# A change to a kernel

A Trainium2 kernel in Tile. Each change is traced through the code before it is run; then its result is given, and at the end why.

## The inputs

From the reference program:

~~~python
D_MODEL = 2048
BATCH = 1
SEQ = 512
DEPTH = 2
HEAD_DIM = 128
N_HEADS_A = D_MODEL // HEAD_DIM
N_KV_A = 4
ROT_DIM = HEAD_DIM // 4
IDX_HEADS = 16
IDX_DIM = 64
IDX_ROT = IDX_DIM // 4
TOPK_MAX = 256
N_HEADS_B = D_MODEL // HEAD_DIM
N_KV_B = 4
BLOCK_Q = 128
PLE_DIM = 256
ROPE_THETA = 500000.0
LN_EPS = 1e-5
N_A_LAYERS = DEPTH // 2
N_B_LAYERS = DEPTH - N_A_LAYERS
ALPHA = (2.0 * DEPTH) ** 0.25
BETA = (8.0 * DEPTH) ** -0.25
WIDTH_A = N_HEADS_A * HEAD_DIM
KVW_A = N_KV_A * HEAD_DIM
SPLITS_A = tuple(int(c) for c in np.cumsum([WIDTH_A, KVW_A, KVW_A, WIDTH_A, IDX_HEADS * IDX_DIM, IDX_DIM]))
COLS_A = WIDTH_A + 2 * KVW_A + WIDTH_A + IDX_HEADS * IDX_DIM + IDX_DIM + IDX_HEADS
WIDTH_B = N_HEADS_B * HEAD_DIM
KVW_B = N_KV_B * HEAD_DIM
kernel_name = "yoco_dsa_stickbreaking_deepnorm_ple"
_drawn_inputs = setup_inputs
def setup_inputs(seed: int = 0) -> dict:
    key = jax.random.key(seed)
    ks = jax.random.split(key, 12)
    nrm = jax.random.normal
    x = nrm(ks[0], (BATCH, SEQ, D_MODEL), jnp.float32)
    p = nrm(ks[1], (DEPTH, BATCH, SEQ, PLE_DIM), jnp.float32)
    positions = jnp.broadcast_to(jnp.arange(SEQ, dtype=jnp.int32)[None, :], (BATCH, SEQ))
    w_in_a = nrm(ks[2], (N_A_LAYERS, D_MODEL, COLS_A), jnp.float32) * D_MODEL ** -0.5
    w_o_a = nrm(ks[3], (N_A_LAYERS, WIDTH_A, D_MODEL), jnp.float32) * (WIDTH_A ** -0.5 * BETA)
    w_kv_b = nrm(ks[4], (D_MODEL, 2 * KVW_B), jnp.float32) * D_MODEL ** -0.5
    w_in_b = nrm(ks[5], (N_B_LAYERS, D_MODEL, 2 * WIDTH_B), jnp.float32) * D_MODEL ** -0.5
    w_o_b = nrm(ks[6], (N_B_LAYERS, WIDTH_B, D_MODEL), jnp.float32) * (WIDTH_B ** -0.5 * BETA)
    ln_g = 1.0 + 0.02 * nrm(ks[7], (DEPTH, D_MODEL), jnp.float32)
    ln_b = 0.02 * nrm(ks[8], (DEPTH, D_MODEL), jnp.float32)
    w_ple = nrm(ks[9], (DEPTH, PLE_DIM, D_MODEL), jnp.float32) * PLE_DIM ** -0.5
    w_ple_gate = nrm(ks[10], (DEPTH, D_MODEL, D_MODEL), jnp.float32) * D_MODEL ** -0.5
    return {"x": x, "p": p, "positions": positions, "w_in_a": w_in_a, "w_o_a": w_o_a,
            "w_kv_b": w_kv_b, "w_in_b": w_in_b, "w_o_b": w_o_b, "ln_g": ln_g, "ln_b": ln_b,
            "w_ple": w_ple, "w_ple_gate": w_ple_gate}
def setup_inputs(seed=0):
    import zlib
    import numpy as np
    out = dict(_drawn_inputs(seed))
    spreads = {}
    factors = {}
    for name, (base, spread) in spreads.items():
        noise = np.random.default_rng([zlib.crc32(name.encode()), seed]).standard_normal(out[name].shape)
        drawn = base * np.exp(spread * noise) if base else spread * noise
        out[name] = __import__('jax').numpy.asarray(drawn.astype(out[name].dtype))
    for name, factor in factors.items():
        out[name] = (out[name] * factor).astype(out[name].dtype)
    return out
~~~

## The kernel

This version passes the check below. Parts that the changes do not touch are left out, as marked.

~~~python
import math
from collections import deque
from contextlib import ExitStack
import concourse.bass as bass
import concourse.tile as tile
from concourse import mybir
from concourse._compat import with_exitstack
from concourse.masks import make_identity
F32 = mybir.dt.float32
F32R = mybir.dt.float32r
I32 = mybir.dt.int32
AF = mybir.ActivationFunctionType
ALU = mybir.AluOpType
PSUM = bass.MemoryType.PSUM
DRAM = bass.MemoryType.DRAM
T = 512
H = T // 2
D = 2048
NK = D // 128
NSEL = 128
ALPHA = 4.0 ** 0.25
HSCALE = 128.0 ** -0.5
FILL = -3.0e38
GONE = -3.4e38
MASK = -1.0e30
C_Q, C_K, C_V, C_G, C_IQ, C_IK = 0, 2048, 2560, 3072, 5120, 6144
HALF_SWAP_16 = [i ^ 16 for i in range(32)]
HALF_SWAP_8 = [i ^ 8 if i < 16 else i for i in range(32)]
def _split_bits(value, bits):
    m, e = math.frexp(value)
    return math.ldexp(math.floor(m * (1 << bits)), e - bits)
TWO_PI_PARTS = []
_rest = 2.0 * math.pi
for _ in range(3):
# ... lines 35 to 37 left out
def run(gen):
    for _ in gen:
        pass
def steps(gen, n):
    for _ in range(n):
        next(gen, None)
def interleave(main, n_main, fill, n_fill, lead=0):
    steps(fill, lead)
    done = 0
    for i, _ in enumerate(main, 1):
        steps(fill, n_fill * i // n_main - done)
        done = n_fill * i // n_main
    run(fill)
def merge(*gens):
    gens = list(gens)
    while gens:
        for g in list(gens):
            if next(g, gens) is gens:
                gens.remove(g)
            else:
                yield
# ... lines 59 to 75 left out
):
# ... lines 77 to 79 left out
    class Paced:
        def __init__(self, engine):
            self.engine_ = engine
        def __getattr__(self, name):
            method = getattr(self.engine_, name)
            if not callable(method):
                return method
            def call(*args, **kw):
                ins = method(*args, **kw)
                if pinned[0]:
                    tc.keep_in_program_order(ins)
                return ins
            return call
    act, dve, pool = (Paced(e) for e in (nc.scalar, nc.vector, nc.gpsimd))
    pool = nc.gpsimd
    top = ctx.enter_context(tc.tile_pool(name="top", bufs=1))
    dram = ctx.enter_context(tc.tile_pool(name="dram", bufs=1, space=DRAM))
    psum = ctx.enter_context(tc.tile_pool(name="psum", bufs=1, space=PSUM))
    ctx.enter_context(tc.manual_schedule(engines={nc.tensor.engine}))
    def bank(i, name="ps"):
        return psum.tile([128, 512], F32, name=name, tag=f"bank{i}")
    def split(hi, lo, src, eng=dve):
        act.activation(hi, src, AF.Copy)
        eng.tensor_tensor(lo, src, hi.bitcast(F32), ALU.subtract)
    def mm3(out, a, b, start, stop):
        pe.matmul(out, a[0], b[0], start=start, stop=False)
        pe.matmul(out, a[0], b[1], start=False, stop=False)
        pe.matmul(out, a[1], b[0], start=False, stop=stop)
    ident = top.tile([128, 128], F32, name="ident")
    make_identity(nc, ident)
    lnc = top.tile([128, 2, 2, NK], F32, name="lnc")
    neg = top.tile([128, 128], F32R, name="neg")
    tri = top.tile([128, 128], F32R, name="tri")
    XH = [top.tile([128, T], F32R, name=f"xh{k}") for k in range(NK)]
    XL = [top.tile([128, T], F32R, name=f"xl{k}") for k in range(NK)]
    F = [top.tile([128, 4, T], F32, name=f"f{c}") for c in range(4)]
    def fblock(n):
        return F[n // 4][:, n % 4]
    zeros = XL[15][:, :128]
    dve.memset(fblock(0)[:, :128], 0.0)
    dve.tensor_copy(zeros, fblock(0)[:, :128])
    spun = bank(7, "spun")
    for _ in range(11):
        pe.matmul(spun[:, :128], zeros, zeros, start=True, stop=True)
    def plain(kb):
        return XH[kb], XL[kb]
    units = []
    def add_job(src, c0, n=512, nk=NK, strassen=False):
        if n <= 128:
            units.extend((src.rearrange("(k p) n -> p k n", p=128)[:, k : k + 8, c0 : c0 + n],) for k in (0, 8))
            return
        step = nk // 2
        for k in range(step):
            a, b = (k, k + step) if strassen else (2 * k, 2 * k + 1)
            units.append((src, a, b, c0, n))
    raws = deque()
    halves = []
    sent = [0]
    def next_raw():
        while sent[0] < len(units) and len(raws) < 3:
            raw = top.tile([128, 2, 512], F32, name="raw", tag="raw", bufs=3)
            unit = units[sent[0]]
            if len(unit) == 1:
                _, k, n = unit[0].shape
            else:
                k, n = 2, unit[-1]
            raw = raw.rearrange("p a n -> p (a n)")[:, : k * n].rearrange("p (k n) -> p k n", k=k)
            if len(unit) == 1:
                nc.sync.dma_start(raw, unit[0])
            else:
                src, a, b, c0, n = unit
                rows = src.rearrange("(k p) n -> p k n", p=128)
                step = b - a
                if sent[0] < 2:
                    for i, cut in enumerate(((0, H if sent[0] else NSEL, T), (0, T))):
                        for lo, hi in zip(cut, cut[1:]):
                            halves.append((raw[:, i, lo:hi], rows[:, a + i * step, c0 + lo : c0 + hi]))
                    if len(halves) == 6:
                        for n in (1, 3, 4, 2, 5, 0):
                            nc.sync.dma_start(*halves[n])
                else:
                    nc.sync.dma_start(raw, rows[:, a : b + 1 : step, c0 : c0 + n])
            raws.append(raw)
            sent[0] += 1
        return raws.popleft()
    class Ahead:
        def __init__(self, items, n):
            self.items, self.n, self.waiting = items, n, deque()
        def prime(self):
            while len(self.waiting) < self.n:
                it = next(self.items, None)
                if it is None:
                    break
                self.waiting.append(it)
            return self
        def __next__(self):
            self.prime()
            it = next(self.items, None)
            if it is not None:
                self.waiting.append(it)
            return self.waiting.popleft()
    def weight_parts():
        return tuple(top.tile([128, 512], F32R, name=n, tag=n, bufs=3) for n in ("wh", "wl"))
    def plain_items(jobs):
        for n, nk in jobs:
            if n <= 128:
                for k in range(0, nk, 4):
# ... lines 187 to 190 left out
                    split(*four, raw[:, k % 8 : k % 8 + 4])
                    yield from zip(*([w[:, a] for a in range(4)] for w in four))
                continue
            for _ in range(nk // 2):
                raw = next_raw()
                for a in range(2):
                    wh, wl = weight_parts()
                    split(wh[:, :n], wl[:, :n], raw[:, a])
                    yield wh, wl
    def first_items():
        for k2 in range(NK // 2):
            x = next_raw()
            if k2:
                for a in range(2):
                    split(*plain(2 * k2 + a), x[:, a])
            if k2 == 2:
                for small, src in ((posi, pos.broadcast_to([128, T])), (rc, rope_c), (lnc, ln_c)):
                    tc.keep_in_program_order(nc.sync.dma_start(small, src))
            for c in range(2):
                raw = next_raw()
                if k2 == 0 and c:
                    split(*(part[:, :NSEL] for part in plain(0)), x[:, 0, :NSEL])
                for a in range(2):
                    wh, wl = weight_parts()
                    if k2 == c == 0:
                        cuts = ((NSEL, T), (0, H), (H, T)) if a == 0 else ((0, T),) * 2
                        for n, (lo, hi) in enumerate(cuts):
                            parts, src = (plain(a), x) if n == 0 else ((wh, wl), raw)
                            hp, lp = (part[:, lo:hi] for part in parts)
                            if n == 0:
                                dve.tensor_copy(hp, src[:, a, lo:hi])
                            else:
                                act.activation(hp, src[:, a, lo:hi], AF.Copy)
                            dve.tensor_tensor(lp, src[:, a, lo:hi], hp.bitcast(F32), ALU.subtract)
                    else:
                        split(wh, wl, raw[:, a])
                    yield wh, wl
    def plain_stream(*jobs):
        return Ahead(plain_items(jobs), 2)
    def gemm_w(items, get, banks, n=512, order=range(NK)):
        for i, kb in enumerate(order):
            wh, wl = next(items)
            x = get(kb)
            for j, out in enumerate(banks):
                a, b = j * 128, min(n, (j + 1) * 128)
                mm3(out[: b - a], (wh[:, a:b], wl[:, a:b]), x, i == 0, i == len(order) - 1)
                yield
    PAIRED = [(c, k) for k in range(4) for c in (0, 1)] + [(c, k) for c in (0, 1) for k in range(4, 8)]
    def gemm_two(items, get, two):
        for c, k2 in PAIRED:
            for kb in (2 * k2, 2 * k2 + 1):
                wh, wl = next(items)
                for j, out in enumerate(two[c]):
                    a, b = j * 128, (j + 1) * 128
                    mm3(out, (wh[:, a:b], wl[:, a:b]), get(kb), kb == 0, kb == NK - 1)
                    yield
    def gemm_x(items, get, banks):
        for kb in range(NK):
            w = next(items)
            xh, xl = get(kb)
            for t, out in enumerate(banks):
                s = slice(t * 128, (t + 1) * 128)
                mm3(out, (xh[:, s], xl[:, s]), w, kb == 0, kb == NK - 1)
                yield
    bg = deque()
    def paced(fn, *args):
        pinned[0] = True
        fn(*args)
        pinned[0] = False
    def one():
        paced(bg.popleft())
    def pumped(gen, every=1):
        for i, _ in enumerate(gen):
            if bg and i % every == 0:
                one()
            yield
    def drain():
        while bg:
            one()
    def strassen_items(widths, wp):
        units = [n for n in widths for _ in range(NK // 2)]
        def prepare(n):
            raw = next_raw()
            rows = n // 256
            q = raw.rearrange("p a (b n) -> p (a b) n", b=2)
            two = [q[:, i].rearrange("p (j c) -> p j c", j=rows) for i in range(4)]
            st = wp.tile([128, 4 * H], F32, name="st", tag="st", bufs=2)[:, : 2 * n]
            st = st.rearrange("p (j i c) -> p j i c", j=rows, i=4)
            dve.tensor_tensor(st[:, :, 0], two[0], two[2], ALU.add)
            dve.tensor_tensor(st[:, :, 2], two[1], two[0], ALU.subtract)
            return q, two, st
        ready = prepare(units[0])
        for u, n in enumerate(units, 1):
            q, two, st = ready
            s1, s2, s3, s4 = (st[:, :, i] for i in range(4))
            dve.tensor_tensor(s2, s1, two[1], ALU.subtract)
            dve.tensor_tensor(s4, two[3], s2, ALU.subtract)
            rows = n // 256
            for j in range(rows):
                wh = top.tile([128, 512], F32R, name="wh", tag="wh", bufs=3)
                wl = top.tile([128, 512], F32R, name="wl", tag="wl", bufs=3)
                sh = wp.tile([128, 4, 128], F32R, name="sh", tag="sh", bufs=3)
                sl = wp.tile([128, 4, 128], F32R, name="sl", tag="sl", bufs=3)
                qh, ql = (w.rearrange("p (b c) -> p b c", b=4)[:, 0:3] for w in (wh, wl))
                split(qh, ql, q[:, 1:4, j * 128 : (j + 1) * 128])
                split(sh, sl, st[:, j])
                if j == rows - 1 and u < len(units):
                    ready = prepare(units[u])
                yield [(qh[:, i], ql[:, i]) for i in range(3)] + [(sh[:, i], sl[:, i]) for i in range(4)]
    def strassen_stream(widths, wp):
        return Ahead(strassen_items(widths, wp), 2)
    def product_banks(first):
        return [bank((first + i) % 8, f"m{i}").rearrange("p (j t) -> p j t", j=2) for i in range(7)]
    def gemm_s(items, C3, M):
        rows = M[0].shape[1]
        for k in range(NK // 2):
            b11, t1 = ((XH[k][:, s], XL[k][:, s]) for s in (slice(0, H), slice(H, T)))
            b21, b22 = ((XH[k + 8][:, s], XL[k + 8][:, s]) for s in (slice(0, H), slice(H, T)))
            t2, t3, t4 = ((C3[k][0][:, i], C3[k][1][:, i]) for i in range(3))
            for j in range(rows):
                pinned[0] = k == j == 0
                a11, a22, a12, s1, s2, s3, s4 = next(items)
                pinned[0] = False
                terms = ((a11, b11), (a12, b21), (s2, t2), (s3, t3), (s1, t1), (s4, b22), (a22, t4))
                for i, (a, b) in enumerate(terms):
                    first, final = (j == 0, j == 1) if rows == 2 else (i % 2 == 0, i % 2 == 1 or i == 6)
                    mm3(M[i][:, j], a, b, k == 0 and first, k == NK // 2 - 1 and final)
                    yield
    def quarter(x, i, j0=0, rows=2):
        j = j0 + rows * (i % 2 == 0)
        t = H * (i in (1, 2))
        return x[:, j : j + rows, t : t + H]
    def combine(wp, M, dst):
        m1, m2, m6, m7, m5, m3, m4 = M
        u = wp.tile([128, 2, H], F32, name="u", tag="u", bufs=1)[:, : m1.shape[1]]
        c11, c22, c12, c21 = (dst(i) for i in range(4))
        pinned[0] = True
        act.activation(u, m1, AF.Copy)
        act.activation(c21, m7, AF.Copy)
        act.activation(c12, m5, AF.Copy)
        dve.tensor_tensor(c11, m2, u, ALU.add)
        dve.tensor_tensor(u, m6, u, ALU.add)
        pinned[0] = False
        def onto(c):
            dve.tensor_tensor(c, c, u, ALU.add)
        def rest():
            dve.tensor_tensor(c22, c12, c21, ALU.add)
            dve.tensor_tensor(c12, m3, c12, ALU.add)
            dve.tensor_tensor(c21, c21, m4, ALU.subtract)
        paced(rest)
        return [lambda c=c: onto(c) for c in (c12, c21, c22)]
    def build_plain(k):
        for n in (k, k + 8):
            split(*plain(n), fblock(n))
    def stream_sums(k, tf, t1, C3):
        x0, x1 = fblock(k), fblock(k + 8)
        b21, b22 = x1[:, 0:H], x1[:, H:T]
        def sums():
            dve.tensor_tensor(t1, x0[:, H:T], x0[:, 0:H], ALU.subtract)
            dve.tensor_tensor(tf[:, 1], b22, x0[:, H:T], ALU.subtract)
            dve.tensor_tensor(tf[:, 0], b22, t1, ALU.subtract)
            dve.tensor_tensor(tf[:, 2], tf[:, 0], b21, ALU.subtract)
        return [sums, lambda: split(*C3[k], tf)]
    def turn_first(k, t1):
        split(XH[k][:, H:T], XL[k][:, H:T], t1)
    def first_chunk(gemm, TF, T1, C3, stream):
# ... lines 357 to 374 left out
    def c3_tiles(wp, ks):
        return [tuple(wp.tile([128, 3, H], F32R, name=f"c3{s}{k}") for s in "hl") for k in ks]
    PAIRS = [n for k in range(8) for n in (k, k + 8)]
# ... lines 378 to 387 left out
    PARTS = [512, 512, 512, 256, 256]
    LAST_PARTS = [512, 512, 512, 256, 128, 128]
    def add_parts(src, parts, first=0):
        for i, n in enumerate(parts):
            if i >= first:
                add_job(src, sum(parts[:i]), n)
    def add_finish(layer, w_o):
        add_parts(w_o, PARTS)
        add_job(pT[layer], 0, nk=2)
        for c in range(4):
            add_job(w_ple[layer], c * 512, nk=2)
        units.extend((w_ple_gate[layer], 2 * k, 2 * k + 1, c * 512, 512) for c, k in PAIRED)
        add_parts(w_ple_gate[layer], LAST_PARTS if layer else PARTS, 2)
# ... lines 401 to 405 left out
    x2 = dram.tile([D, T], F32, name="x2")
# ... lines 407 to 415 left out
    def rope_tables(wk, Ct, St, inv, sgn, posf):
        ang = wk.tile([128, T], F32, name="ang", tag="ang", bufs=2)
        kk = wk.tile([128, T], F32, name="kk", tag="kk", bufs=2)
# ... lines 419 to 430 left out
        return [
            lambda: dve.tensor_scalar(ang, posf, inv, None, ALU.mult),
            lambda: dve.tensor_scalar(kk, ang, 1.0 / (2.0 * math.pi), None, ALU.mult),
            lambda: dve.tensor_scalar(kk, kk, magic, None, ALU.add),
            lambda: dve.tensor_scalar(kk, kk, -magic, None, ALU.add),
            *reduce,
            *last,
        ]
    spin = [0]
    def spare(name, first=4):
        spin[0] = (spin[0] + 1) % 3
        return bank(first + spin[0], name)
    def mm_banks(name):
        return [bank(j, name) for j in range(4)]
    ss = tc.tile_pool
    pa_ = ExitStack()
    pa = pa_.enter_context(ss(name="pa", bufs=1))
    am = [pa.tile([128, 128 * (i + 1)], F32, name=f"am{i}") for i in range(4)]
    pq_ = ExitStack()
    pq = pq_.enter_context(ss(name="pq", bufs=1))
    Cq = pq.tile([128, T], F32, name="Cq")
    Sq = pq.tile([128, T], F32, name="Sq")
    def all_items():
        yield from first_items()
        yield from plain_items([(80, NK), *[(512, NK)] * 10])
    items = Ahead(all_items(), 2)
    pi_ = ExitStack()
    ip = pi_.enter_context(ss(name="pi", bufs=1, side="right"))
    Ci = ip.tile([128, T], F32, name="Ci")
    Si = ip.tile([128, T], F32, name="Si")
    B1 = ip.tile([128, T], F32R, name="B1")
    B2 = ip.tile([128, T], F32R, name="B2")
    iws = ip.tile([128, 3, 16], F32, name="iws")
    stacks = {}
    rc = ip.tile([128, 4], F32, name="rc")
    posi = ip.tile([128, T], I32, name="posi")
    posf = ip.tile([128, T], F32, name="posf")
    LATE = T - NSEL
    late = slice(NSEL, T)
    def index_piece(c, j, rw):
        sa = ip.tile([128, LATE], F32R, name=f"sa{c}{j}")
        sb = ip.tile([128, LATE], F32R, name=f"sb{c}{j}")
        stacks[8 * c + 2 * j], stacks[8 * c + 2 * j + 1] = sa, sb
        def turn():
            sw = ip.tile([128, LATE], F32, name="isw", tag="isw", bufs=2)
            dve.stream_shuffle(sw, rw, HALF_SWAP_8)
            dve.tensor_tensor(sw, sw, Si[:, late], ALU.mult)
            dve.tensor_tensor(rw, rw, Ci[:, late], ALU.mult)
            dve.tensor_tensor(rw, rw, sw, ALU.add)
        def stack():
            act.activation(sa[0:64], rw[0:64], AF.Copy)
            act.activation(sb[64:128], rw[64:128], AF.Copy)
            dve.tensor_tensor(sa[64:128], rw[0:64], sa[0:64].bitcast(F32), ALU.subtract)
            dve.tensor_tensor(sb[0:64], rw[64:128], sb[64:128].bitcast(F32), ALU.subtract)
        bg.extend((turn, stack))
    def index_chunk(c, banks):
        for j in range(4):
            rw = ip.tile([128, LATE], F32, name="irw", tag="irw", bufs=4)
            act.activation(rw, banks[j], AF.Copy)
            index_piece(c, j, rw)
    def signs():
        trf = ip.tile([128, 128], F32, name="trf")
        pool.memset(trf, -1.0)
        dve.tensor_copy(neg, trf)
        pool.affine_select(out=trf, in_=trf, pattern=[[-1, 128]], compare_op=ALU.is_ge, fill=0.0, base=0, channel_multiplier=1)
        dve.tensor_copy(tri, trf)
    def late_plain(kb):
        return tuple(x[:, late] for x in plain(kb))
    def late_banks(where):
        return [bank(b, "iq")[:, :LATE] for b in where]
    def first_pair(banks):
        for k2 in range(NK // 2):
            for outs, get in zip(banks, (late_plain, plain)):
                for kb in (2 * k2, 2 * k2 + 1):
                    wh, wl = next(items)
                    for j, out in enumerate(outs):
                        s = slice(j * 128, (j + 1) * 128)
                        mm3(out, (wh[:, s], wl[:, s]), get(kb), kb == 0, kb == NK - 1)
                        yield
    bg.append(signs)
    bg.append(lambda: dve.tensor_copy(posf, posi))
    for table in ((Ci, Si, rc[:, 0:1], rc[:, 1:2]), (Cq, Sq, rc[:, 2:3], rc[:, 3:4])):
        bg.extend(rope_tables(ip, *table, posf))
    banks = late_banks((4, 5, 6, 7))
    kbanks = mm_banks("k")
    gemm = first_pair((banks, kbanks))
    steps(gemm, 32)
    gemm = pumped(gemm, 2)
    steps(gemm, NK * 8 - 32 - 8)
    index_chunk(0, banks)
    run(gemm)
    KF = [pq.tile([128, T], F32, name="kf", tag="kf", bufs=4) for g in range(4)]
    for g in range(4):
        act.activation(KF[g], kbanks[g], AF.Copy)
    ps = bank(4, "ik")
    run(pumped(gemm_w(items, plain, [ps], 80)))
    drain()
    ik = ip.tile([128, T], F32, name="ik")
    iksw = ip.tile([128, T], F32, name="iksw")
    pool.memset(ik[64:128], 0.0)
    act.activation(ik[0:80], ps[0:80], AF.Copy)
    dve.stream_shuffle(iksw[0:32], ik[0:32], HALF_SWAP_8)
    dve.tensor_tensor(iksw[0:32], iksw[0:32], Si[0:32], ALU.mult)
    dve.tensor_tensor(ik[0:32], ik[0:32], Ci[0:32], ALU.mult)
    dve.tensor_tensor(ik[0:32], ik[0:32], iksw[0:32], ALU.add)
    act.activation(B1[0:64], ik[0:64], AF.Copy)
    act.activation(B2[64:128], ik[0:64], AF.Copy)
    dve.tensor_tensor(B1[64:128], ik[0:64], B1[0:64].bitcast(F32), ALU.subtract)
    dve.tensor_tensor(B2[0:64], ik[0:64], B1[0:64].bitcast(F32), ALU.subtract)
    banks = late_banks(range(4))
    gemm = gemm_w(items, late_plain, banks)
    steps(gemm, 24)
    pt = bank(5, "iwt")
    for i in range(1, 4):
        pe.transpose(pt[:, (i - 1) * 128 : i * 128], ik[:, i * 128 : (i + 1) * 128], ident)
    for i in range(1, 4):
        o = (i - 1) * 128 + 64
        dve.tensor_scalar(iws[:, i - 1], pt[:, o : o + 16], 1.0 / 32.0, None, ALU.mult)
    run(gemm)
    index_chunk(1, banks)
    def index_scores():
        for i in range(1, 4):
            w = 128 * (i + 1)
            for h in range(16):
                ps = spare("isc", 0)
                st = stacks[h][:, (i - 1) * 128 : i * 128]
                pe.matmul(ps[:, :w], st, B1[:, :w], start=True, stop=False)
                pe.matmul(ps[:, :w], st, B2[:, :w], start=False, stop=True)
                rl = ip.tile([128, T], F32, name="rl", tag="rl", bufs=3)
                act.activation(rl[:, :w], ps[:, :w], AF.Relu)
                wcol = iws[:, i - 1, h : h + 1]
                if h == 0:
                    dve.tensor_scalar(am[i], rl[:, :w], wcol, None, ALU.mult)
                else:
                    dve.scalar_tensor_tensor(am[i], rl[:, :w], wcol, am[i], ALU.mult, ALU.add)
                yield
            diag = am[i][:, i * 128 : w]
            pool.affine_select(out=diag, in_=diag, pattern=[[-1, 128]], compare_op=ALU.is_ge, fill=FILL, base=0, channel_multiplier=1)
        pool.memset(am[0], 0.0)
        pool.affine_select(out=am[0], in_=am[0], pattern=[[-1, 128]], compare_op=ALU.is_ge, fill=MASK, base=0, channel_multiplier=1)
    banks = [bank(b, "v") for b in (4, 5, 6, 7)]
    interleave(index_scores(), 48, pumped(gemm_x(items, plain, banks)), 40, lead=22)
# ... lines 573 to 576 left out
    K = [tuple(pkv.tile([128, T], F32R, name=f"k{s}{g}") for s in "hl") for g in range(4)]
    V = [tuple(pkv.tile([128, 512], F32R, name=f"v{s}{t}") for s in "hl") for t in range(4)]
    def split_queries(g):
        Q = []
        for h in range(4):
            q = tuple(pkv.tile([128, T], F32R, name=f"q{s}", tag=f"q{s}", bufs=4) for s in "hl")
            split(*q, F[g][:, h])
            Q.append(q)
        return Q
    def rope(x):
        sw = pq.tile([128, T], F32, name="sw", tag="sw", bufs=1)
        r, s = x[0:32], sw[0:32]
        dve.stream_shuffle(s, r, HALF_SWAP_16)
        dve.tensor_tensor(s, s, Sq[0:32], ALU.mult)
        dve.tensor_tensor(r, r, Cq[0:32], ALU.mult)
        dve.tensor_tensor(r, r, s, ALU.add)
    for g in range(4):
        bg.append(lambda g=g: rope(KF[g]))
        bg.append(lambda g=g: split(*K[g], KF[g]))
    def topk(i):
        w = 128 * (i + 1)
        wk = pq.tile([128, T], F32, name="wk", tag="wk", bufs=1)[:, :w]
        m8 = pq.tile([128, 8], F32, name="m8", tag="m8", bufs=2)
        def first():
            dve.max(m8, am[i])
            dve.match_replace(wk, m8, am[i], GONE)
        def more():
            dve.max(m8, wk)
            dve.match_replace(wk, m8, wk, GONE)
        def mask():
            dve.tensor_tensor(am[i], wk, am[i], ALU.is_equal)
            dve.tensor_scalar(am[i], am[i], MASK, None, ALU.mult)
        return [first] + [more] * (NSEL // 8 - 1) + [mask]
    for i in range(1, 4):
        bg.append(lambda i=i: bg.extendleft(reversed(topk(i))))
    for t in range(4):
        split(*V[t], banks[t])
    for g in range(4):
        banks = [bank(b + 4 * (g % 2), "q") for b in range(4)]
        run(pumped(gemm_w(items, plain, banks), 3))
        for h in range(4):
            act.activation(F[g][:, h], banks[h], AF.Copy)
            if g < 3:
                bg.append(lambda g=g, h=h: rope(F[g][:, h]))
    drain()
    Q = split_queries(0)
    for h in range(4):
        rope(F[3][:, h])
    pq_.close()
    pb_ = ExitStack()
    pb = pb_.enter_context(ss(name="pb", bufs=1))
    def attend(g, Q):
        d = slice(g * 128, (g + 1) * 128)
        P = {}
        def scores(i):
            w = 128 * (i + 1)
            s = slice(i * 128, w)
            sm = pb.tile([128, 4, 4], F32, name="sm", tag="sm", bufs=2)
            P[i] = pb.tile([128, 4, 384 + 128 * (i % 2)], F32, name="p", tag=f"p{i % 2}")
            for h in range(4):
                ps = spare("s")
                mm3(ps[:, :w], [q[:, s] for q in Q[h]], [k[:, :w] for k in K[g]], True, True)
                p = P[i][:, h, :w]
                mx, nm, rs, ri = (sm[:, h, j : j + 1] for j in range(4))
                dve.tensor_tensor_reduce(p, ps[:, :w], am[i], 1.0, GONE, ALU.add, ALU.max, mx)
                dve.tensor_scalar(nm, mx, -HSCALE, None, ALU.mult)
                act.activation(p, p, AF.Exp, bias=nm, scale=HSCALE, accum_out=rs)
                dve.reciprocal(ri, rs)
                dve.tensor_scalar(p, p, ri, None, ALU.mult)
                yield
        def apply(i):
            po = bank(7, "o")
            ready = []
            def values(kb, parts):
                mm3(po, [v[:, d] for v in V[kb]], parts, kb == 0, kb == i)
            for kb in range(i + 1):
                pt = spare("pt")
                for h in range(4):
                    pe.transpose(pt[:, h * 128 : (h + 1) * 128], P[i][:, h, kb * 128 : (kb + 1) * 128], ident)
                parts = tuple(pb.tile([128, 512], F32R, name=f"p{x}", tag=f"p{x}", bufs=2) for x in "hl")
                split(*parts, pt)
                yield
                if ready:
                    values(*ready.pop())
                    yield
                ready.append((kb, parts))
            values(*ready.pop())
            act.activation(F[g][:, :, i * 128 : (i + 1) * 128], po.rearrange("p (h q) -> p h q", h=4), AF.Copy)
            yield
        yield from scores(0)
        for i in range(4):
            yield from merge(*([scores(i + 1)] if i < 3 else []), apply(i))
    for g in range(4):
        banks = mm_banks("g")
        interleave(attend(g, Q), 36, gemm_w(items, plain, banks), 50 - 6 * (g == 0), lead=8 + 6 * (g == 0))
        if g < 3:
            Q = split_queries(g + 1)
        for h in range(4):
            sg = pb.tile([128, T], F32, name="sg", tag="sg", bufs=2)
            act.activation(sg, banks[h], AF.Silu)
            dve.tensor_tensor(F[g][:, h], F[g][:, h], sg, ALU.mult)
    pb_.close()
    pkv_.close()
    pa_.close()
    def finish_layer(layer, resid, last, keep, early, ahead):
        def chunk_rows(src, c):
            return src[c * 512 : (c + 1) * 512, :].rearrange("(j p) t -> p j t", p=128)
        E8 = [
            kept.enter_context(tc.tile_pool(name=f"e{i}{layer}", bufs=1, side="right")).tile([128, 4, T], F32, name=f"E{i}")
            for i, kept in enumerate(keep)
        ]
        fp_ = ExitStack()
        fp = fp_.enter_context(tc.tile_pool(name=f"fp{layer}", bufs=1, side="right"))
        E = [E8[n // 4][:, n % 4] for n in range(8)] + [fp.tile([128, T], F32, name=f"e{n}") for n in range(8, NK)]
        S = fp.tile([128, T], F32, name="S")
        rs = fp.tile([128, T], F32, name="rs")
        lp_ = ExitStack()
        lp = lp_.enter_context(tc.tile_pool(name=f"ln{layer}", bufs=1, side="right"))
        Qs, cen = (lp.tile([128, T], F32, name=n) for n in ("Qs", "cen"))
        def parts_of(src):
            parts = tuple(lp.tile([128, T], F32R, name=n, tag=n, bufs=2) for n in ("th", "tl"))
            split(*parts, src)
            return parts
        def total(parts, b, between):
            h, l = parts
            ps = bank(b, "sum")
            pe.matmul(ps, neg, h, start=True, stop=False)
            steps(between, 1)
            pe.matmul(ps, neg, l, start=False, stop=True)
            return ps
        def square(n):
            if n == 0:
                act.activation(Qs, fblock(n), AF.Square)
                return
            sq = lp.tile([128, T], F32, name="sq", tag="sq", bufs=2)
            act.activation(sq, fblock(n), AF.Square)
            dve.tensor_tensor(Qs, Qs, sq, ALU.add)
        def moments(n):
            dve.tensor_tensor(S, S, fblock(n), ALU.add)
            square(n)
        def centre(n):
            dve.tensor_tensor(fblock(n), fblock(n), cen, ALU.subtract)
            square(n)
        def centre_block(n):
            dve.tensor_tensor(fblock(n), fblock(n), dm, ALU.subtract)
        def centred_residual(n):
            y = fblock(n)
            dve.scalar_tensor_tensor(y, y, ALPHA, cen, ALU.mult, ALU.subtract)
        def onto(n, b):
            dve.tensor_tensor(fblock(n), fblock(n), b, ALU.add)
# ... lines 727 to 729 left out
        gemm = gemm_w(wo, plain, banks)
# ... lines 731 to 738 left out
        def first_onto(j, b):
            y = F[0][:, j]
            dve.scalar_tensor_tensor(y, y, ALPHA, b, ALU.mult, ALU.add)
        def sum_first(j):
            if j == 1:
                dve.tensor_tensor(S, F[0][:, 0], F[0][:, 1], ALU.add)
            elif j:
                dve.tensor_tensor(S, S, F[0][:, j], ALU.add)
# ... lines 747 to 749 left out
        def gemm_part(stream, c, n, where, every):
            banks = [bank(b, f"o{c}") for b in where]
            return banks, pumped(gemm_w(stream, plain, banks, n), every)
# ... lines 753 to 765 left out
        banks, gemm = gemm_part(wo, 3, 256, (0, 1), 2)
        bg.extend(lambda n=n: centred_residual(n) for n in range(12, 16))
# ... lines 768 to 772 left out
        banks, gemm = gemm_part(wo, 3, 256, (2, 3), 2)
        steps(gemm, 28)
        raw = next_raw()
        PT = []
        for a in range(2):
            h, l = (lp.tile([128, T], F32R, name=f"pt{x}{a}") for x in "hl")
# ... lines 779 to 783 left out
        act.activation(cen, cen, AF.Copy, scale=0.25)
# ... lines 785 to 792 left out
        def embed(c, where):
            banks = [bank(b, "pe") for b in where]
            yield from gemm_w(pitems, PT.__getitem__, banks, order=range(2))
            for j in range(4):
                act.activation(E[4 * c + j], banks[j], AF.Copy)
        run(embed(0, (4, 5, 6, 7)))
        second = embed(1, (0, 1, 2, 3))
        steps(second, 2)
        yps = total(s_parts, 4, second)
        dm, va, sd = S, Qs, cen
        steps(second, 2)
        qps = total(q_parts, 5, second)
        dve.scalar_tensor_tensor(dm, yps, -1.0 / D, cen, ALU.mult, ALU.subtract)
        dve.tensor_tensor(va, dm, dm, ALU.mult)
        dve.scalar_tensor_tensor(va, qps, -1.0 / D, va, ALU.mult, ALU.subtract)
        dve.tensor_scalar(va, va, 1.0e-5, None, ALU.add)
        act.activation(rs, va, AF.Abs_reciprocal_sqrt)
        run(second)
        centre_block(0)
        dve.tensor_tensor(sd, rs, rs, ALU.mult)
        dve.scalar_tensor_tensor(sd, sd, -0.5, va, ALU.mult, ALU.mult)
        dve.scalar_tensor_tensor(rs, sd, 1.5, rs, ALU.add, ALU.mult)
        run(embed(2, (6, 7, 0, 1)))
        fourth = embed(3, (2, 3, 4, 5))
        steps(fourth, 4)
        parts = LAST_PARTS if layer else PARTS
        gitems = plain_stream(*[(n, NK) for n in parts]).prime()
        def normalise(n):
            y = fblock(n)
            if n:
                centre_block(n)
            dve.tensor_tensor(y, y, rs, ALU.mult)
            affine = dict(bias=lnc[:, 1, layer, n : n + 1], scale=lnc[:, 0, layer, n : n + 1])
            hi, lo = plain(n)
            act.activation(hi, y, AF.Identity, **affine)
            act.activation(y, y, AF.Identity, **affine)
            dve.tensor_tensor(lo, y, hi.bitcast(F32), ALU.subtract)
        normalise(0)
        run(fourth)
        two = [[bank(b, f"g{c}") for b in where] for c, where in enumerate(((6, 7, 0, 1), (2, 3, 4, 5)))]
        gemm = gemm_two(gitems, plain, two)
        for k in range(1, NK):
            paced(normalise, k)
            steps(gemm, 5 if k > 1 else 4)
        steps(gemm, 22)
        lp_.close()
        tc.keep_in_program_order(nc.scalar.preload_act_table_set("sigmoid_and_others"))
        early = early(E8)
        with tc.tile_pool(name=f"pe{layer}", bufs=1, side="right") as ep:
            def gated(n, b, t=slice(0, T)):
                sg = ep.tile([128, T], F32, name="sg", tag="sg", bufs=4)[:, t]
                act.activation(sg, b[:, t], AF.Sigmoid)
                dve.tensor_tensor(sg, sg, E[n][:, t], ALU.mult)
                dve.tensor_tensor(fblock(n)[:, t], fblock(n)[:, t], sg, ALU.add)
            def store(n, k, t=slice(0, T)):
                rows = last[n * 128 : (n + k) * 128, t].rearrange("(j p) t -> p j t", p=128)
                nc.sync.dma_start(rows, F[n // 4][:, n % 4 : n % 4 + k, t])
            def close(n, b):
                for t in (slice(0, H), slice(H, T)):
                    gated(n, b, t)
                    store(n, 1, t)
            first = 0
            banks = two[0]
            plan = list(zip(parts[1:], ((2, 3, 4, 5), (6, 7, 0, 1), (4, 5), (6, 7)))) + [(0, ())]
            if layer:
                plan[3:] = [(128, (0,)), (128, (1,)), (0, ())]
            for c, (n, where) in enumerate(plan):
                for j, b in enumerate(banks):
                    if len(banks) == 1:
                        bg.append(lambda n=first, b=b: close(n, b))
                        continue
                    bg.append(lambda n=first + j, b=b: gated(n, b))
                    if j % 2:
                        bg.append(lambda n=first + j - 1: store(n, 2))
                first += len(banks)
                if first == 12:
                    bg.extend(early)
# ... lines 870 to 888 left out
    def first_sums(E8):
        shared.extend(E8)
        C3.extend(c3_tiles(ps_.enter_context(tc.tile_pool(name="sp0", bufs=1)), range(4)))
        flat, first = (e.rearrange("p n t -> p (n t)") for e in E8)
        TF.extend(flat[:, n : n + 3 * H].rearrange("p (i t) -> p i t", i=3) for n in (0, 2 * T))
        T1.extend(first[:, n * H : (n + 1) * H] for n in range(8))
        return [piece for k in range(4) for piece in stream_sums(k, TF[k % 2], T1[k], C3)]
    def first_blocks(gemm):
        for k in range(2):
            paced(build_plain, k)
            steps(gemm, 5)
        kitems.prime()
    pk_, pv_ = ExitStack(), ExitStack()
    finish_layer(0, xT, x2, (pk_, pv_), first_sums, first_blocks)
    with ps_:
        sp = ps_.enter_context(tc.tile_pool(name="sp1", bufs=1))
# ... lines 905 to 907 left out
        gemm = gemm_w(kitems, plain, banks, order=PAIRS)
# ... lines 909 to 911 left out
        def turn_values(t):
            s = slice(t * 128, (t + 1) * 128)
            ps = bank(2, "vt")
            for g in range(4):
                pe.transpose(ps[:, g * 128 : (g + 1) * 128], Vf[:, g, s], ident)
            act.activation(Vf[:, :, s], ps.rearrange("p (g d) -> p g d", g=4), AF.Copy)
        for n, dst in enumerate((Vf, *F)):
            M = product_banks(4 - n)
# ... lines 920 to 930 left out
    pc = pc_.enter_context(tc.tile_pool(name="pc", bufs=1))
    K, Q = {}, {}
    V = [tuple(pc.tile([128, 4, 128], F32R, name=f"v{s}{t}") for s in "hl") for t in range(4)]
    def split_keys(g):
        K[g] = tuple(pc.tile([128, T], F32R, name=f"k{s}", tag=f"k{s}", bufs=2) for s in "hl")
        split(*K[g], Kf[:, g])
    def split_values(t):
        split(*V[t], Vf[:, :, t * 128 : (t + 1) * 128])
    def split_scaled(g, i):
        qh, ql = (pc.tile([128, 4, 128], F32R, name=f"q{s}", tag=f"q{s}", bufs=4) for s in "hl")
        src = F[g][:, :, i * 128 : (i + 1) * 128]
        act.activation(qh, src, AF.Copy, scale=HSCALE)
        dve.scalar_tensor_tensor(ql, src, HSCALE, qh.bitcast(F32), ALU.mult, ALU.subtract)
        Q[i] = tuple(a.rearrange("p h q -> p (h q)") for a in (qh, ql))
    def restore(raw, k):
        split(XH[k][:, H:T], XL[k][:, H:T], raw[:, k % 4])
    def gate_items():
        for k, n in ((0, 6), (4, 2)):
            yield from plain_items([(512, n)])
            raw = next_raw()
            bg.extend(lambda raw=raw, k=k: restore(raw, k) for k in range(k, k + 4))
        yield from plain_items([(512, 8), *[(512, NK)] * 3])
    items = Ahead(gate_items(), 2)
    def gate_first(banks):
        for kb in (*range(8, NK), *range(8)):
            wh, wl = next(items)
            for j, out in enumerate(banks):
                s = slice(j * 128, (j + 1) * 128)
                mm3(out, (wh[:, s], wl[:, s]), plain(kb), kb == 8, kb == 7)
                yield
    bg.append(lambda: split_keys(0))
    for i in range(4):
        bg.append(lambda i=i: split_scaled(0, i))
        bg.append(lambda i=i: split_values(i))
    banks = mm_banks("g")
    gemm = pumped(gate_first(banks))
# ... lines 967 to 970 left out
    def work():
        return px.tile([128, 512], F32, name="wk", tag="wk", bufs=4)
    def strict(ap):
        v = ap.rearrange("p (h q) -> p h q", h=4)
        pool.affine_select(out=v, in_=v, pattern=[[0, 4], [1, 128]], compare_op=ALU.is_gt, fill=0.0, base=0, channel_multiplier=-1)
    def sticks(g, Q):
# ... lines 977 to 981 left out
        def logits(u):
# ... lines 983 to 988 left out
            sp = px.tile([128, 512], F32, name="run", tag="run", bufs=2) if keep else work()
# ... lines 990 to 995 left out
            parts = tuple(px.tile([128, 512], F32R, name=f"s{s}", tag=f"s{s}", bufs=4) for s in "hl")
# ... lines 997 to 1002 left out
            elif kb:
                below = tuple(px.tile([128, 512], F32R, name=f"r{s}", tag=f"s{s}", bufs=4) for s in "hl")
# ... lines 1005 to 1008 left out
        def weights(u):
# ... lines 1010 to 1018 left out
            parts = tuple(px.tile([128, 512], F32R, name=f"a{s}", tag=f"a{s}", bufs=2) for s in "hl")
            split(*parts, a)
            state[u] = parts
        def values(u):
            i, kb = units[u]
            if kb == i:
                out[i] = bank(7, "o")
            mm3(out[i], [v[:, g] for v in V[kb]], state.pop(u), kb == i, kb == 0)
            if kb == 0:
                act.activation(F[g][:, :, i * 128 : (i + 1) * 128], out[i].rearrange("p (h q) -> p h q", h=4), AF.Copy)
# ... lines 1029 to 1036 left out
    for g in range(4):
# ... lines 1038 to 1041 left out
        if g < 3:
            bg.append(lambda g=g: split_keys(g + 1))
        interleave(sticks(g, Q), 30 + 4, gemm, 52 if g else 40, lead=8 * (g > 0))
        if g < 3:
            for i in range(4):
                split_scaled(g + 1, i)
        for h in range(4):
            sg = work()
            act.activation(sg, banks[h], AF.Silu)
            dve.tensor_tensor(F[g][:, h], F[g][:, h], sg, ALU.mult)
    px_.close()
    pk_.close()
# ... lines 1054 to 1056 left out
def kernel(x, p, positions, w_in_a, w_o_a, w_kv_b, w_in_b, w_o_b, ln_g, ln_b, w_ple, w_ple_gate):
    import numpy as np
    import concourse.bacc as _bacc
    from concourse.bass_utils import run_bass_kernel_spmd as _run
    def inverse_frequencies(half):
        j = np.arange(half, dtype=np.float32) / np.float32(half)
        return (np.float32(1.0) / (np.float32(500000.0) ** j)).astype(np.float32)
    rope = np.zeros((128, 4), np.float32)
    fi, fq = inverse_frequencies(8), inverse_frequencies(16)
    for base in (0, 64):
        for j in range(8):
            rope[base + j, 0:2] = fi[j], -1.0
            rope[base + 8 + j, 0:2] = fi[j], 1.0
    for j in range(16):
        rope[j, 2:4] = fq[j], -1.0
        rope[16 + j, 2:4] = fq[j], 1.0
    lay = np.ascontiguousarray
    ln = np.stack([np.asarray(ln_g), np.asarray(ln_b)]).reshape(2, 2, NK, 128)
    ins = {
        "xT": lay(np.asarray(x)[0].T),
        "pT": lay(np.asarray(p)[:, 0].transpose(0, 2, 1)),
        "pos": lay(np.asarray(positions)),
        "rope_c": rope,
        "ln_c": lay(ln.transpose(3, 0, 1, 2)),
        "w_in_a": lay(np.asarray(w_in_a)[0]),
        "w_o_a": lay(np.asarray(w_o_a)[0]),
# ... lines 1083 to 1089 left out
    args = [
        nc.dram_tensor(n, a.shape, mybir.dt.from_np(a.dtype), kind="ExternalInput").ap() for n, a in ins.items()
    ]
    args.append(nc.dram_tensor("out_0_dram", (D, T), F32, kind="ExternalOutput").ap())
    with tile.TileContext(nc, schedule_with_timeline_sim=True) as tc:
        trunk_kernel(tc, *args)
    r = _run(nc, [ins], core_ids=[0])
    return lay(np.asarray(r.results[0]["out_0_dram"]).T)[None]
~~~

## The check

Each version is built for the chip and then run in the instruction-level simulator with its race detector on. The run must end, and the outputs must be finite and agree with the reference within bounds. A version can fail by a data race, a semaphore race, a deadlock, NaN or inf, wrong values, a read of memory that it has not written, or a refusal by the build. The simulator fills memory that was never written with NaN and refuses most reads of bytes that still belong to an earlier tile. Tile gives a tile its slot at its first write; tiles of one tag take their slots in the order in which the code first writes them, while other ready work may be reordered; a deadlock over slots is found when the kernel is built. The race detector takes semaphore waits and drains, with what follows from them, as order. Queue order serves between TensorE's matmuls and transposes, except in the row-tile case below; on another engine it does not order a compute instruction's write after an earlier compute instruction's read, whatever the distance. It also counts as data races, when nothing orders them, two engines on one PSUM bank and 32-partition quadrant, reads included; two matmuls from different row tiles of one tiling mode into one bank and quadrant; and two Pool instructions in which different Q7 cores both read or both write the same 16 partitions, the cores being counted from each operand's start partition. A wait on an engine's compute instruction covers its earlier compute instructions. Most reads of SBUF or PSUM bytes last written under another tensor's name are refused, padding included.

## Change 1, to the kernel above

~~~diff
--- before.py
+++ after.py
@@ -119,8 +119,8 @@
     dve.memset(fblock(0)[:, :128], 0.0)
     dve.tensor_copy(zeros, fblock(0)[:, :128])
     spun = bank(7, "spun")
-    for _ in range(11):
-        pe.matmul(spun[:, :128], zeros, zeros, start=True, stop=True)
+    for _ in range(6):
+        pe.matmul(spun.rearrange("p (a n) -> p a n", a=4), zeros, zeros.unsqueeze(1).broadcast_to([128, 4, 128]), start=True, stop=True)
     def plain(kb):
         return XH[kb], XL[kb]
     units = []
@@ -204,8 +204,12 @@
                 for a in range(2):
                     split(*plain(2 * k2 + a), x[:, a])
             if k2 == 2:
-                for small, src in ((posi, pos.broadcast_to([128, T])), (rc, rope_c), (lnc, ln_c)):
-                    tc.keep_in_program_order(nc.sync.dma_start(small, src))
+                tc.keep_in_program_order(nc.sync.dma_start(rc, rope_c))
+            if k2 in (2, 3):
+                half = slice(64 * (k2 - 2), 64 * (k2 - 1))
+                tc.keep_in_program_order(nc.sync.dma_start(posi[half], pos.broadcast_to([64, T])))
+            if k2 == NK // 2 - 1:
+                tc.keep_in_program_order(nc.sync.dma_start(lnc, ln_c))
             for c in range(2):
                 raw = next_raw()
                 if k2 == 0 and c:
@@ -307,14 +311,22 @@
             b11, t1 = ((XH[k][:, s], XL[k][:, s]) for s in (slice(0, H), slice(H, T)))
             b21, b22 = ((XH[k + 8][:, s], XL[k + 8][:, s]) for s in (slice(0, H), slice(H, T)))
             t2, t3, t4 = ((C3[k][0][:, i], C3[k][1][:, i]) for i in range(3))
+            sides = (b11, b21, t2, t3, t1, b22, t4)
+            terms = []
             for j in range(rows):
                 pinned[0] = k == j == 0
                 a11, a22, a12, s1, s2, s3, s4 = next(items)
                 pinned[0] = False
-                terms = ((a11, b11), (a12, b21), (s2, t2), (s3, t3), (s1, t1), (s4, b22), (a22, t4))
-                for i, (a, b) in enumerate(terms):
-                    first, final = (j == 0, j == 1) if rows == 2 else (i % 2 == 0, i % 2 == 1 or i == 6)
-                    mm3(M[i][:, j], a, b, k == 0 and first, k == NK // 2 - 1 and final)
+                terms.append((a11, a12, s2, s3, s1, s4, a22))
+                if k:
+                    order = [(i, j) for i in range(7)]
+                elif j == rows - 1:
+                    order = [(i, n) for some in (range(3), range(3, 7)) for n in range(rows) for i in some]
+                else:
+                    continue
+                for i, n in order:
+                    first, final = (n == 0, n == 1) if rows == 2 else (i % 2 == 0, i % 2 == 1 or i == 6)
+                    mm3(M[i][:, n], terms[n][i], sides[i], k == 0 and first, k == NK // 2 - 1 and final)
                     yield
     def quarter(x, i, j0=0, rows=2):
         j = j0 + rows * (i % 2 == 0)
@@ -463,7 +475,7 @@
     iws = ip.tile([128, 3, 16], F32, name="iws")
     stacks = {}
     rc = ip.tile([128, 4], F32, name="rc")
-    posi = ip.tile([128, T], I32, name="posi")
+    posi = Si.bitcast(I32)
     posf = ip.tile([128, T], F32, name="posf")
     LATE = T - NSEL
     late = slice(NSEL, T)
@@ -514,14 +526,16 @@
     banks = late_banks((4, 5, 6, 7))
     kbanks = mm_banks("k")
     gemm = first_pair((banks, kbanks))
-    steps(gemm, 32)
+    steps(gemm, 48)
     gemm = pumped(gemm, 2)
-    steps(gemm, NK * 8 - 32 - 8)
+    steps(gemm, NK * 8 - 48 - 8)
     index_chunk(0, banks)
     run(gemm)
     KF = [pq.tile([128, T], F32, name="kf", tag="kf", bufs=4) for g in range(4)]
+    KP = pq.tile([128, T], F32, name="rp", tag="rp", bufs=1)
     for g in range(4):
         act.activation(KF[g], kbanks[g], AF.Copy)
+        act.activation(KP[32 * g : 32 * g + 32], KF[g][0:32], AF.Copy)
     ps = bank(4, "ik")
     run(pumped(gemm_w(items, plain, [ps], 80)))
     drain()
@@ -583,15 +597,18 @@
             split(*q, F[g][:, h])
             Q.append(q)
         return Q
-    def rope(x):
+    def rope(heads, packed):
         sw = pq.tile([128, T], F32, name="sw", tag="sw", bufs=1)
-        r, s = x[0:32], sw[0:32]
-        dve.stream_shuffle(s, r, HALF_SWAP_16)
-        dve.tensor_tensor(s, s, Sq[0:32], ALU.mult)
-        dve.tensor_tensor(r, r, Cq[0:32], ALU.mult)
-        dve.tensor_tensor(r, r, s, ALU.add)
+        def turn():
+            dve.stream_shuffle(sw, packed, HALF_SWAP_16)
+            dve.tensor_tensor(sw, sw, Sq, ALU.mult)
+            dve.tensor_tensor(packed, packed, Cq, ALU.mult)
+        def back(h):
+            rows = slice(32 * h, 32 * h + 32)
+            dve.tensor_tensor(heads[h][0:32], packed[rows], sw[rows], ALU.add)
+        return [turn] + [lambda h=h: back(h) for h in range(4)]
+    bg.extend(rope(KF, KP))
     for g in range(4):
-        bg.append(lambda g=g: rope(KF[g]))
         bg.append(lambda g=g: split(*K[g], KF[g]))
     def topk(i):
         w = 128 * (i + 1)
@@ -614,14 +631,17 @@
     for g in range(4):
         banks = [bank(b + 4 * (g % 2), "q") for b in range(4)]
         run(pumped(gemm_w(items, plain, banks), 3))
+        packed = pq.tile([128, T], F32, name="rp", tag="rp", bufs=1)
         for h in range(4):
             act.activation(F[g][:, h], banks[h], AF.Copy)
-            if g < 3:
-                bg.append(lambda g=g, h=h: rope(F[g][:, h]))
+            act.activation(packed[32 * h : 32 * h + 32], F[g][0:32, h], AF.Copy)
+        pieces = rope([F[g][:, h] for h in range(4)], packed)
+        if g < 3:
+            bg.extend(pieces)
     drain()
     Q = split_queries(0)
-    for h in range(4):
-        rope(F[3][:, h])
+    for piece in pieces:
+        piece()
     pq_.close()
     pb_ = ExitStack()
     pb = pb_.enter_context(ss(name="pb", bufs=1))
@@ -665,14 +685,19 @@
             yield
         yield from scores(0)
         for i in range(4):
-            yield from merge(*([scores(i + 1)] if i < 3 else []), apply(i))
+            following = scores(i + 1) if i < 3 else iter(())
+            if i == 0:
+                for _ in range(2):
+                    next(following)
+                    yield
+            yield from merge(following, apply(i))
     for g in range(4):
         banks = mm_banks("g")
         interleave(attend(g, Q), 36, gemm_w(items, plain, banks), 50 - 6 * (g == 0), lead=8 + 6 * (g == 0))
         if g < 3:
             Q = split_queries(g + 1)
         for h in range(4):
-            sg = pb.tile([128, T], F32, name="sg", tag="sg", bufs=2)
+            sg = pb.tile([128, T], F32, name="sg", tag="sg", bufs=3)
             act.activation(sg, banks[h], AF.Silu)
             dve.tensor_tensor(F[g][:, h], F[g][:, h], sg, ALU.mult)
     pb_.close()
@@ -828,12 +853,15 @@
             act.activation(y, y, AF.Identity, **affine)
             dve.tensor_tensor(lo, y, hi.bitcast(F32), ALU.subtract)
         normalise(0)
+        steps(fourth, 2)
+        paced(normalise, 1)
         run(fourth)
         two = [[bank(b, f"g{c}") for b in where] for c, where in enumerate(((6, 7, 0, 1), (2, 3, 4, 5)))]
         gemm = gemm_two(gitems, plain, two)
-        for k in range(1, NK):
+        steps(gemm, 4)
+        for k in range(2, NK):
             paced(normalise, k)
-            steps(gemm, 5 if k > 1 else 4)
+            steps(gemm, 5)
         steps(gemm, 22)
         lp_.close()
         tc.keep_in_program_order(nc.scalar.preload_act_table_set("sigmoid_and_others"))
@@ -1067,9 +1095,10 @@
         for j in range(8):
             rope[base + j, 0:2] = fi[j], -1.0
             rope[base + 8 + j, 0:2] = fi[j], 1.0
-    for j in range(16):
-        rope[j, 2:4] = fq[j], -1.0
-        rope[16 + j, 2:4] = fq[j], 1.0
+    for base in range(0, 128, 32):
+        for j in range(16):
+            rope[base + j, 2:4] = fq[j], -1.0
+            rope[base + 16 + j, 2:4] = fq[j], 1.0
     lay = np.ascontiguousarray
     ln = np.stack([np.asarray(ln_g), np.asarray(ln_b)]).reshape(2, 2, NK, 128)
     ins = {
~~~

### Trace

1. Hunks in order.
 - Warm-up: 11 matmuls of 128 columns become 6 of 512 columns into bank 7, moving operand `zeros` repeated four times.
 - `first_items`: `rc` at k2=2, `posi` in partition halves at k2=2 and 3, `lnc` at k2=7.
 - `gemm_s`: at k=0 all rows are fetched first, then issued as i=0..2 per row and i=3..6 per row; touches wh/wl/sh/sl (bufs 3) and the M banks.
 - `posi` becomes `Si.bitcast(I32)`.
 - The pump starts after 48 steps instead of 32.
 - Rope is packed: tag `rp` (bufs 1) in `pq`, full-height shuffle and multiplies, adds back per head; the rope constants are replicated at 32, 64 and 96.
 - `attend`: two steps of `scores(1)` come before the merge; `sg` bufs 2 to 3.
 - `finish_layer`: `normalise(1)` moves into `fourth`.

2. Warm-up. `zeros` is `XL[15][:, :128]`, written by `dve.tensor_copy(zeros, ...)` before the first read. The output [128,4,128] is 512 fp32 values, exactly one bank. The moving operand's partitions stay in dim 0, and the step 0 is in the free dimension. Contents of bank 7 are never read; the next user of the tag starts with `start=True`.

3. Does the I32 copy in Si get overwritten before it is read? `bg` holds `signs`, then `dve.tensor_copy(posf, posi)`, then the table pieces. The printed table pieces read `posf`, and St is an output of pieces queued after the copy. Both views are of one tile, Si, so the name is the same and the write after the read is tracked. The slices are 0:64 at k2=2 and 64:128 at k2=3, so all 128 partitions are written.

4. Is the second half traced before the copy? One k2 gives 4 items and 16 steps. 48 steps consume items 0..11. `Ahead` has produced m+2 when m is taken, so item 12, whose branch issues the second DMA, came with item 10. The copy pops at pumped step i=2, after that. `rc` is issued at k2=2, before the tables. `lnc` is first read in `normalise`, far later.

5. Pump count: 128−48−8 = 72 pumped steps, then `index_chunk(0)` at step 120. Its banks 4..7 are complete there, because the last 8 steps belong to `kbanks`. Its `turn` reads of Ci and Si queue behind the tables in a FIFO, and `drain()` precedes the use of Si for `ik`. Fewer pops only defer work.

6. `gemm_s` values. Old pairs: a11·b11, a12·b21, s2·t2, s3·t3, s1·t1, s4·b22, a22·t4. The new tuple `(a11, a12, s2, s3, s1, s4, a22)` against `sides = (b11, b21, t2, t3, t1, b22, t4)` gives the same seven. At k>0 the order is `(i, j)` with `terms[j]`, the current row. At rows=1, k=0 the order is i=0..6 as before.

7. Could a start flag clear another row's sum? With rows=2, M[i] holds both rows in one bank. The Trainium skill's PSUM page says a `first_mm` clears the bits of the whole bank and not the data, so the start must come once and first. `first` is `n == 0`, and for every i the n=0 product precedes n=1: order (0,0),(1,0),(2,0),(0,1),(1,1),(2,1),(3,0).. Row 1 finds bits clear and overwrites. With rows=1, even i starts and odd i follows in the shared bank, unchanged.

8. Does the reordering read a side before `first_chunk` (partly left out) builds it? Row 1's i=0..2 move to steps 4..6, but row 0 has read the same sides in steps 1..3. Row 0's i=3..6 and row 1's tail come no earlier than row 0's i=3 did. There are still 14 yields. No side is read earlier than before.

9. Slots: taking item 1 at k=0 produces item 3, which needs the slot of item 0, whose matmuls are traced later. Is there a cycle? Item 3's split waits on item 0's matmuls; those need items 0 and 1, the sides and the M banks, none of which comes from item 3. TensorE's program order has item 0 first. `pinned[0]` is False at j=1, so item 3's ACT and DVE work is free to move behind pinned combines or turns. The `prepare` in it writes `st` (bufs 2), whose oldest readers are the splits of items 0 and 1. No cycle shows in printed lines; the risk left is how pinned work ranks against an earlier unpinned instruction.

10. Packed rope, the `rp` slot. Pops ahead of g=0's pieces: 5 + 4 + 3·18 = 63. Each g pops up to 22 (64 steps, every third): 22, 44, 66, 78. Thus the writes of g=1's `packed` are traced at 44 while g=0's pieces run at 64..68. Cycle? Those unpinned ACT copies wait for `back` of g=0, a pinned DVE chain behind topk, which waits on none of g=1's copies into `packed`. The F[1] evacuations do not use the slot, so banks free and TensorE continues. g=1's `turn` follows its copies; g=2 repeats this, and all 78 pieces pop inside g=3. First writes of `rp` and of `sw` both go K, 0, 1, 2, 3.

11. Rope values. Head h lands at partitions 32h; Cq and Sq now have live rows at every base of 32, and the shuffle works inside each 32. `back` adds `packed[rows]` and `sw[rows]`, both starting in quadrant h, as the Trainium skill's VectorE page advises, and writes heads[h][0:32]. The ACT copies from F[0:32] are traced before `back` writes there. K splits queue behind the five K pieces. For g=0 the drain precedes `split_queries(0)`; g=3's pieces run before `pq_.close()`. Columns 0:2 for the index rope are untouched.

12. Space in the index phase: `ip` loses posi (2048 bytes) and `pq` gains rp (2048), so the sum is unchanged. Attention phase: top 124672, pa 5120, pkv 49152, pb 128+6144+8192+8192+6144 = 28800, in all 207744. The limit is about 208 KiB, leaving about 5,000 bytes. It fits.

13. `attend`: the yields stay 16 + 20 = 36. `merge` removes `iter(())` at once for i=3. P[1] (tag p1) is written after the previous group's apply(3) was traced. `spare` still rotates banks 4, 5, 6, each emptied by the DVE or ACT read traced beside it. A third `sg` only loosens waits.

14. `finish_layer`: `fourth` has 8 steps; 4, then 2, then the rest. `embed` reads PT, not XH[1], so `normalise(1)` may overwrite plain(1) once `wo` has read it. dm and rs are final after `run(second)` and the refinements. The steps total 4 + 14·5 = 74, as before. kb=1 is read from step 5; kb=2 at step 17 with normalise(2) after step 4; kb=15 at step 93 with normalise(15) after step 69.

15. Weighing: no value fault, bank conflict or unwritten read appears. The riskiest new access is item 3's write into item 0's weight slot ahead of item 0's matmuls, closed because those matmuls need nothing that comes from item 3. The `rp` inversion closes the same way. The forecast is a pass, with a slot deadlock as the main alternative.

Verdict before the run: it passes the check (chance of passing: 80 in 100).

### Result

The version passed the check. It also gave the right result on a Trainium2 chip.

## Why change 1 passed

A near version read memory that it had not written, or went out of bounds:

~~~text
RuntimeError: Attempt to read data for sbuf tensor posi_140 (id: 58) accessed memory that's partially uninitialized
~~~

From that version to this one (the hunks that bear on the fault; 7 others are left out):

~~~diff
--- before.py
+++ after.py
@@ -468,5 +476,5 @@
     stacks = {}
     rc = ip.tile([128, 4], F32, name="rc")
-    posi = ip.tile([128, T], I32, name="posi")
+    posi = Si.bitcast(I32)
     posf = ip.tile([128, T], F32, name="posf")
     LATE = T - NSEL
@@ -519,12 +527,14 @@
     kbanks = mm_banks("k")
     gemm = first_pair((banks, kbanks))
-    steps(gemm, 32)
+    steps(gemm, 48)
     gemm = pumped(gemm, 2)
-    steps(gemm, NK * 8 - 32 - 8)
+    steps(gemm, NK * 8 - 48 - 8)
     index_chunk(0, banks)
     run(gemm)
     KF = [pq.tile([128, T], F32, name="kf", tag="kf", bufs=4) for g in range(4)]
+    KP = pq.tile([128, T], F32, name="rp", tag="rp", bufs=1)
     for g in range(4):
         act.activation(KF[g], kbanks[g], AF.Copy)
+        act.activation(KP[32 * g : 32 * g + 32], KF[g][0:32], AF.Copy)
     ps = bank(4, "ik")
     run(pumped(gemm_w(items, plain, [ps], 80)))
~~~

The easiest place to break is the pair of half-height DMAs into `posi`. One k2 of `first_pair` takes 4 items over 16 steps, and `Ahead` produces item m+2 when item m is taken. The DMA of rows 64:128 comes with item 12, so it is traced when item 10 is taken, before the matmul of step 41.

`bg` holds `signs` first and `dve.tensor_copy(posf, posi)` second, and `pumped(gemm, 2)` pops one on every second step. With `steps(gemm, 48)` they pop after steps 49 and 51, so both halves are written in trace order before the read.

The near version already had the split DMAs but kept `steps(gemm, 32)`. Its copy popped after step 35, six steps before the second DMA was traced. Its message, "posi_140 ... partially uninitialized", fits rows 64:128; the row range is inferred, since the message prints none. The rule is the check's: most reads need bytes written earlier under the same tensor's name; and the dependency that Tile adds by itself for a read can only point to a write already traced.

`posi = Si.bitcast(I32)` adds a reuse of bytes. The copy to `posf` is queued ahead of the table pieces, and both views belong to one tile. The alias alone does not supply the missing half. The alias with 32 steps is not run.

The trace in hindsight. The forecast was right. Step 4 decided it: it placed item 12's DMA at the taking of item 10 and the copy after the 48 steps. It did not work out that 32 steps would fail.

Step 10 is false in "all 78 pieces pop inside g=3": 66 pops fall in g=0 to g=2, and pops 67 to 78 fall in g=3. Its conclusion that the queue empties there holds.

Step 9 left a risk open for item 3's weight slot, and step 10 argued that the `rp` slot has no cycle; both slots are written in trace order ahead of older readers, and step 15 kept a slot deadlock as the main alternative. The build and the run settle that for this code. Step 8 rested partly on the left-out `first_chunk`, and step 3 on the left-out lines of `rope_tables`.

To carry over. When a load is split so that one part is issued from a later item of a prefetching generator, count the step at which that item is produced, and check that every queued reader is popped after it.
